# A change to a kernel

A Trainium2 kernel in raw Bass. Each change is traced through the code before it is run; then its result is given, and at the end why.

## The inputs

From the reference program:

~~~python
D_MODEL = 1024
BATCH = 1
SEQ = 256
DEPTH = 2
HEAD_DIM = 64
DIFF_HEADS = 4
DIFF_VDIM = 2 * HEAD_DIM
SB_HEADS = 8
DIFF_WIDTH = DIFF_HEADS * DIFF_VDIM
SB_WIDTH = SB_HEADS * HEAD_DIM
MIX_WIDTH = DIFF_WIDTH + SB_WIDTH
DIFF_QK = DIFF_HEADS * 2 * HEAD_DIM
SB_QK = SB_HEADS * HEAD_DIM
IN_WIDTH = 2 * DIFF_QK + DIFF_WIDTH + 2 * SB_QK + SB_WIDTH
Q_BLOCK = 128
PEER_HEADS = 8
N_KEYS = 128
N_EXPERTS = N_KEYS * N_KEYS
PEER_TOPK = 16
HALF_Q = 128
QUERY_DIM = 2 * HALF_Q
TOKEN_CHUNK = 128
DEEPNORM_ALPHA = (2.0 * DEPTH) ** 0.25
DEEPNORM_BETA = (8.0 * DEPTH) ** -0.25
LN_EPS = 1e-5
RMS_EPS = 1e-5
DH = 64
QBLK = 128
NSA_HEADS = 8
NSA_GROUPS = 2
NSA_R = NSA_HEADS // NSA_GROUPS
L_CMP = 32
D_CMP = 16
CMP_HIDDEN = 128
L_SLC = 64
N_SEL = 8
WINDOW = 512
MLA_HEADS = 4
MLA_NOPE = 64
MLA_ROPE = 32
MLA_V = 64
MLA_Q_LORA = 384
MLA_KV_LORA = 128
ROPE_THETA = 10000.0
FOX_HEADS = 4
XA_HEADS = 4
MEM_LEN = 256
D_FF = 4 * D_MODEL
T5_BUCKETS = 32
T5_MAX_DIST = 128
NEG = -1e30
def setup_inputs(seed=0):
    out = dict(first_inputs(seed))
    for name, value in second_inputs(seed + 1).items():
        if name != "x":
            out[name + "_2"] = value
    return out
def setup_inputs(seed=0):
    import zlib
    import numpy as np
    out = dict(_drawn_inputs(seed))
    spreads = {}
    factors = {'lam_q2': 3.022,
     'subln_g': 4.596,
     'cmp_pe_2': 7.113,
     'mla_q_norm_2': 8.0,
     'mla_kv_norm_2': 8.0}
    for name, (base, spread) in spreads.items():
        noise = np.random.default_rng([zlib.crc32(name.encode()), seed]).standard_normal(out[name].shape)
        drawn = base * np.exp(spread * noise) if base else spread * noise
        out[name] = __import__('jax').numpy.asarray(drawn.astype(out[name].dtype))
    for name, factor in factors.items():
        out[name] = (out[name] * factor).astype(out[name].dtype)
    return out
~~~

## The kernel

This version passes the check below. Parts that the changes do not touch are left out, as marked.

~~~python
import itertools
import math
from contextlib import ExitStack
import numpy as np
import concourse.bass as bass
from concourse import mybir
F32 = mybir.dt.float32
F32R = mybir.dt.float32r
U32 = mybir.dt.uint32
ALU = mybir.AluOpType
ACT = mybir.ActivationFunctionType
AX = mybir.AxisListType
P = 128
SEQ, D = 256, 1024
TT = SEQ // P
KC = D // P
LAYERS = 2
SLOTS = 4
TILE = 2048
NEG = -1e30
ALPHA = (2.0 * LAYERS) ** 0.25
HD = 64
# ... lines 23 to 26 left out
A_KEYS = A_LN1 + 1
A_WQ = A_KEYS + 1
A_EXP = A_WQ + 8
# ... lines 30 to 37 left out
B_GATE = B_CMP + 2
# ... lines 39 to 53 left out
BLK = 16
GATES = SEQ * P // 2
BF16 = mybir.dt.bfloat16
ARENA = GATES + BLK * 512 + 2 * TILE + 2 * KC * SEQ + 2 * (P + 4 * P // 2) * 4
EARLY = 12
# ... lines 59 to 78 left out
class Steps:
    def __init__(self, eng, sem, start, per_layer, layer):
        self.eng, self.sem, self.n = eng, sem, 0
        self.start, self.per_layer, self.layer = start, per_layer, layer
    def after(self, ins):
        self.n += 1
        ins.then_inc(self.sem, 1)
        self.eng.wait_ge(self.sem, self.layer * self.per_layer + (self.start + self.n))
# ... lines 87 to 89 left out
def program(nc, stream, x_in, consts, table, scratch, out):
    ctx = ExitStack()
    with ctx:
        def sb(name, shape, dt=F32):
            return ctx.enter_context(nc.sbuf_tensor(name, shape, dt))
        def sem(name):
            return ctx.enter_context(nc.semaphore(name))
        x = sb("x", [P, TT, D])
        xT = sb("xT", [P, KC, SEQ])
# ... lines 99 to 102 left out
        arena_at = nc.sbuf_base
# ... lines 104 to 115 left out
        ps = [ctx.enter_context(nc.psum_tensor(f"ps{i}", [P, 512], F32)) for i in range(8)]
# ... lines 117 to 125 left out
        x_h, x_l = part("x_h", KC, SEQ), part("x_l", KC, SEQ)
# ... lines 127 to 139 left out
        def room(n, start=None):
            if start is not None:
                at[0] = start
            at[0] += n
            assert at[0] <= ARENA
            return arena[:, at[0] - n:at[0]]
        def slot(k):
            return ring[:, k % SLOTS, :]
        def low_of(k):
            return ring_l[:, k % SLOTS, :]
        def chunks(k):
            return slot(k).rearrange("p (c n) -> p c n", c=KC)
        slot_full = [sem(f"slot_full{s}") for s in range(SLOTS)]
        tile_done = sem("tile_done")
        small_read = sem("small_read")
        loaded = sem("loaded")
        ln_var, ln_std, ln_x = sem("ln_var"), sem("ln_std"), sem("ln_x")
        acc_first, ln_half = sem("acc_first"), sem("ln_half")
        xt_mm, xt_ready = sem("xt_mm"), sem("xt_ready")
        dve_step = sem("dve_step")
        stored = sem("stored")
        PA, PB = A_TILES // SLOTS, B_TILES // SLOTS
        def arrived(eng, block, l, k, i=0):
            base = l * PA if block == 1 else l * PB + LAYERS * PA
            eng.wait_ge(slot_full[k % SLOTS], (base + i + (k // SLOTS + 1)) * 16)
        def finished(eng, block, l, k, i=0):
            base = l * A_TILES if block == 1 else l * B_TILES + LAYERS * A_TILES
            eng.wait_ge(tile_done, base + 4 * i + (k + 2))
        def up_features(w, src, bank):
            for fb in range(2):
                for c in range(KC):
                    last = nc.tensor.matmul(ps[bank][:, fb * SEQ:(fb + 1) * SEQ], w[:, c, fb * P:(fb + 1) * P],
                                            src[:, c, :], start=(c == 0), stop=(c == KC - 1))
            return last
# ... lines 174 to 180 left out
        def up_tokens(w, src, bank, n=256):
# ... lines 182 to 194 left out
        def down_by_tokens(tiles, first, ready=None):
# ... lines 196 to 212 left out
            for which in range(len(tiles)):
                some(1, 1, which).then_inc(tile_done, 1)
        def up_as_turned(pe, m, w, bank, release):
            for fb in range(2):
                for c in range(KC):
                    if fb == 0:
                        pe.wait_ge(xt_ready, 2 * KC * m + (KC + c + 1))
                    if fb == 1 and c == KC // 2:
                        release()
                    last = nc.tensor.matmul(ps[bank][:, fb * SEQ:(fb + 1) * SEQ], w[:, c, fb * P:(fb + 1) * P],
                                            xT[:, c, :], start=(c == 0), stop=(c == KC - 1))
            return last
        def norm_read(pe, n):
            pe.wait_ge(ln_x, n * TT + TT)
            pe.sem_inc(tile_done, 1)
# ... lines 228 to 237 left out
        def act_turned(act, m, tt, first, last, which=None):
            for c in range(first, last):
# ... lines 240 to 247 left out
                ins.then_inc(xt_ready, 1)
        def act_norm(act, n, which, other=None):
# ... lines 250 to 269 left out
        def dve_norm(dve, step, n, block, l, k, added):
# ... lines 271 to 304 left out
            for tt in range(TT):
                nc.vector.tensor_tensor(x[:, tt, :], x[:, tt, :], slot(k)[:, D:2 * D], ALU.add).then_inc(ln_x, 1)
        sc_first = sem("sc_first")
        sc_mm, sm_max, sm_exp, sm_p = sem("sc_mm"), sem("sm_max"), sem("sm_exp"), sem("sm_p")
        pt_mm, pt_ev, pv_mm = sem("pt_mm"), sem("pt_ev"), sem("pv_mm")
# ... lines 310 to 345 left out
        def act_units(act, base, units, fill_out=None, after=None):
            def exps(u):
# ... lines 348 to 350 left out
                klen = units[u]["keys"]
                for m in range(2):
                    last = nc.scalar.activation(E[:, u % 2, m, 0:klen], S[:, u % 2, m, 0:klen], ACT.Exp,
# ... lines 354 to 356 left out
            for u in range(len(units)):
# ... lines 358 to 364 left out
                n, maps = units[u]["keys"] // P, units[u]["turned"]
                nc.scalar.activation(PT[:, u % 2, 0:maps, 0:n, :],
                                     ps[6][:, :].rearrange("p (m k q) -> p m k q", m=2, k=2)[:, 0:maps, 0:n, :],
                                     ACT.Copy).then_inc(pt_ev, 1)
                if after is not None:
                    after(u)
        def dve_units(dve, step, base, units, scale_probs, after=None):
            def bias(u):
                w = units[u]
                klen = w["keys"]
# ... lines 375 to 381 left out
                elif w["minus"] is None:
# ... lines 383 to 385 left out
                else:
                    for m in range(2):
                        last = nc.vector.scalar_tensor_tensor(s[:, m, :], raw[:, m, :], w["minus"][m], w["table"][m],
                                                              ALU.subtract, ALU.add)
# ... lines 390 to 400 left out
        def plain_scale(unit, u, step):
            klen = unit["keys"]
# ... lines 403 to 411 left out
        S = room(1024).rearrange("p (u m k) -> p u m k", u=2, m=2)
# ... lines 413 to 430 left out
        cand = room(TT * 256).rearrange("p (t n) -> p t n", t=TT)
        cand2 = room(TT * 256).rearrange("p (t n) -> p t n", t=TT)
        best = room(TT * P).rearrange("p (t h n) -> p t h n", t=TT, h=8)
        pos = room(TT * P).bitcast(U32).rearrange("p (t h n) -> p t h n", t=TT, h=8)
        half_u = room(2 * P).bitcast(U32).rearrange("p (s h n) -> p s h n", s=2, h=8)
        half_f = room(2 * P).rearrange("p (s h n) -> p s h n", s=2, h=8)
        hot = room(8 * 256).rearrange("p (h n a) -> p h n a", h=8, a=16)
        chosen = room(TT * 3 * P).rearrange("p (t s k) -> p t s k", t=TT, s=3)
        gexp = room(TT * P).rearrange("p (t h n) -> p t h n", t=TT, h=8)
# ... lines 440 to 446 stand in the diff
            sem(n) for n in ("o_copied", "ms_ready", "ms_root", "o_scaled", "ot_mm", "mix_ready"))
        z_mm, z_kept, z_abs, z_exp, z_log, z_fail = (
            sem(n) for n in ("z_mm", "z_kept", "z_abs", "z_exp", "z_log", "z_fail"))
        z_sum, z_exp_in, z_w, z_pv, z_out = (sem(n) for n in ("z_sum", "z_exp_in", "z_w", "z_pv", "z_out"))
        keys_ready, wq_ev, key_mm, key_ev = sem("keys_ready"), sem("wq_ev"), sem("key_mm"), sem("key_ev")
        g_diff, g_exp, chosen_ready, sel_mm, sel_ev = (
            sem(n) for n in ("g_diff", "g_exp", "chosen_ready", "sel_mm", "sel_ev"))
        hot_ready, hot_mm, gate_ev = sem("hot_ready"), sem("hot_mm"), sem("gate_ev")
# ... lines 455 to 460 stand in the diff
            for h in range(4):
                off = 0 if qt else P
                t = alibi[:, h, off:256]
                diff_units.append(dict(keys=P * (qt + 1), qt=qt, h=h, table=[t, t], scale=1.0, minus=None, gate=None,
                                       turned=1))
        def diff_scores(w, m, out):
            part = slice(64 * m, 64 * m + 64)
            return nc.tensor.matmul(out, qk[part, w["h"], w["qt"] * P:(w["qt"] + 1) * P],
                                    qk[part, 4 + w["h"], 0:w["keys"]], start=True, stop=True)
        def diff_values(w, m, pt):
            if m:
                return diff_values.last
            n = w["keys"] // P
# ... lines 474 to 478 left out
        def diff_scale(unit, u, step):
            klen = unit["keys"]
# ... lines 481 to 485 left out
        def tile_chunks(t):
            return t.rearrange("p (c n) -> p c n", c=KC)
        def pe_up(pe, k, s, g, i, j, between=None):
            pe.wait_ge(lo_ready, 2 * s + 8 * i + (2 * j + 2))
            pe.wait_ge(u_act, g + 4 * i + (j + 1))
            uh, ul = tile_chunks(tile_h[:, j % 2, :]), tile_chunks(low_of(k + j))
            for fb in range(2):
                out = ps[4 + j % 2][:, fb * SEQ:(fb + 1) * SEQ]
                f = slice(fb * P, (fb + 1) * P)
                for c in range(KC):
                    nc.tensor.matmul(out, uh[:, c, f], x_h[:, c, :], start=(c == 0), stop=False)
                    nc.tensor.matmul(out, uh[:, c, f], x_l[:, c, :], start=False, stop=False)
                    ins = nc.tensor.matmul(out, ul[:, c, f], x_h[:, c, :], start=False, stop=(c == KC - 1))
                    if c == 2 and between is not None:
                        between(fb)
            ins.then_inc(tile_done, 1)
        def pe_up_block(pe, k, s, g, x_split):
            with pe.Fori(0, BLK // 4) as i:
                pe.wait_ge(xl_ready, x_split + 1)
                for j in range(4):
                    pe_up(pe, k, s, g, i, j)
        def pe_down_block(pe, k, s, g, first, last):
            def add(i, j, opens=False):
# ... lines 509 to 514 left out
                ins.then_inc(tile_done, 1)
            def products(j, b, tt, half, start=False, stop=False):
                t = slice(b * SEQ + tt * P, b * SEQ + (tt + 1) * P)
                wh, wl = w_hl[j % 2][:, 0, t], w_hl[j % 2][:, 1, t]
                out = ps[2 * tt + half][:, :]
                n = slice(b * D + half * 512, b * D + half * 512 + 512)
                vh, vl = tile_h[:, j % 2, n], low_of(k + j)[:, n]
                nc.tensor.matmul(out, wh, vh, start=start, stop=False)
                nc.tensor.matmul(out, wh, vl, start=False, stop=False)
                return nc.tensor.matmul(out, wl, vh, start=False, stop=stop)
            def add_last_two(i):
# ... lines 526 to 536 left out
                for half in range(2):
                    ins = products(2, 1, 1, half)
                    if half:
                        ins.then_inc(tile_done, 1)
# ... lines 541 to 544 left out
                ins.then_inc(tile_done, 1)
# ... lines 546 to 548 left out
            with pe.Fori(1 if first else 0, BLK // 4 - (1 if last else 0)) as i:
# ... lines 550 to 555 left out
        def pe_project(pe, kind, k, s, j, bank):
            pe.wait_ge(lo_ready, 2 * s + (2 * j + 2))
            wh, wl = tile_chunks(tile_h[:, j % 2, :]), tile_chunks(low_of(k + j))
            for a in range(2):
                part = slice(a * P, (a + 1) * P)
                out = ps[bank][:, a * SEQ:(a + 1) * SEQ]
                for c in range(KC):
                    if kind == "features":
                        three = ((wh[:, c, part], x_h[:, c, :]), (wh[:, c, part], x_l[:, c, :]),
                                 (wl[:, c, part], x_h[:, c, :]))
                    else:
                        three = ((x_h[:, c, part], wh[:, c, :]), (x_h[:, c, part], wl[:, c, :]),
                                 (x_l[:, c, part], wh[:, c, :]))
# ... lines 569 to 571 left out
        def act_high_half(act, k, j, hf):
            n = slice(1024 * hf, 1024 * hf + 1024)
            nc.scalar.activation(tile_h[:, j % 2, n], slot(k + j)[:, n], ACT.Copy).then_inc(hi_ready, 1)
        def dve_low_half(dve, k, s, j, hf):
            n = slice(1024 * hf, 1024 * hf + 1024)
            dve.wait_ge(hi_ready, 2 * s + (2 * j + hf + 1))
            nc.vector.tensor_tensor(low_of(k + j)[:, n], slot(k + j)[:, n], tile_h[:, j % 2, n].bitcast(F32),
                                    ALU.subtract).then_inc(lo_ready, 1)
        def act_high(act, block, l, k, i, j):
            arrived(act, block, l, k + j, i)
            finished(act, block, l, k + j - 2, i)
            for hf in range(2):
                n = slice(1024 * hf, 1024 * hf + 1024)
                nc.scalar.activation(tile_h[:, j % 2, n], slot(k + j)[:, n], ACT.Copy).then_inc(hi_ready, 1)
        def act_apply(act, block, l, k, i, j, func):
            finished(act, block, l, k + j, i)
            nc.scalar.activation(hbuf[:, bass.ds(4 * i + j, 1), :].rearrange("p o n -> p (o n)"),
                                 ps[4 + j % 2][:, :], func).then_inc(u_act, 1)
        def act_up_block(act, block, l, k, func, between=None, split=0):
            def part(i, first):
                for j in range(4):
# ... lines 593 to 598 left out
                    act_apply(act, block, l, k, i, j - 1, func)
            part(0, True)
            with act.Fori(1, BLK // 4) as i:
                part(i, False)
        def act_down_block(act, block, l, k, g, func, between=None):
            def part(i, first):
                for j in range(4):
# ... lines 606 to 609 left out
                    nc.scalar.activation(w_hl[j % 2][:, 0, :], hbuf[:, bass.ds(4 * i + j, 1), :].rearrange("p o n -> p (o n)"),
                                         ACT.Copy).then_inc(wh_ready, 1)
                    if first and j == 0:
                        act_apply(act, block, l, k - BLK, BLK // 4 - 1, 3, func)
            part(0, True)
            with act.Fori(1, BLK // 4) as i:
                part(i, False)
        def dve_low(dve, k, s, i, j):
            for hf in range(2):
                n = slice(1024 * hf, 1024 * hf + 1024)
                dve.wait_ge(hi_ready, 2 * s + 8 * i + (2 * j + hf + 1))
                nc.vector.tensor_tensor(low_of(k + j)[:, n], slot(k + j)[:, n], tile_h[:, j % 2, n].bitcast(F32),
                                        ALU.subtract).then_inc(lo_ready, 1)
        def dve_up_block(dve, k, s, between=None):
            with dve.Fori(0, BLK // 4) as i:
# ... lines 625 to 628 left out
        def dve_down_block(dve, k, s, g, factor, gates_built=None):
            with dve.Fori(0, BLK // 4) as i:
                if gates_built is not None:
                    dve.wait_ge(gate_ev, gates_built + 2)
                for j in range(4):
                    h = hbuf[:, bass.ds(4 * i + j, 1), :].rearrange("p o n -> p (o n)")
                    h2 = h.rearrange("p (b t) -> p b t", b=2)
                    dve.wait_ge(u_act, g + 4 * i + (j + 3))
                    nc.vector.tensor_tensor(h2, h2, factor(h2, i, j), ALU.mult).then_inc(u_prod, 1)
                    dve_low(dve, k, s, i, j)
                    dve.wait_ge(wh_ready, g + 4 * i + (j + 1))
                    nc.vector.tensor_tensor(w_hl[j % 2][:, 1, :], h, w_hl[j % 2][:, 0, :].bitcast(F32), ALU.subtract)\
                        .then_inc(u_w, 1)
        def act_split_x(act):
            nc.scalar.activation(x_h[:, :, :], xT[:, :, :], ACT.Copy).then_inc(xh_ready, 1)
        def dve_split_x(dve, n):
# ... lines 645 to 650 stand in the diff
            def small_and_norm_read():
                norm_read(pe, 2 * l)
                pe.wait_ge(small_read, l + 1)
                pe.sem_inc(tile_done, 1)
            arrived(pe, 1, l, A_PROJ)
            up_as_turned(pe, 2 * l, chunks(A_PROJ), 4, small_and_norm_read).then_inc(tile_done, 1)
            pe.wait_ge(xl_ready, 2 * l + 1)
            for j in range(1, 6):
                if j >= 4:
                    pe.wait_ge(proj_ev, l * 12 + (j - 3))
                pe_project(pe, "features" if j < 4 else "tokens", A_PROJ, l * SPLIT_A - 1, j,
                           4 + j % 4).then_inc(tile_done, 1)
            pe.wait_ge(proj_ev, l * 12 + 6)
            def proj_piece(u, part):
                at = 10 * u + 5 * part
                for n, m in (divmod(a, 16) for a in range(at, at + 5)):
                    k = A_PROJ + 6 + n
                    if m == 0:
                        arrived(pe, 1, l, k)
                        if n >= 3:
                            pe.wait_ge(proj_ev, l * 12 + 6 + (n - 2))
                    last = up_piece("features" if n < 4 else "tokens", chunks(k), xT, (7, 2, 3)[n % 3], m, m + 1)
                    if m == 15:
                        last.then_inc(tile_done, 1)
# ... lines 675 to 677 left out
            def sb_scores(h):
                part = slice(64 * (h % 2), 64 * (h % 2) + 64)
                q, kk = 8 + h // 2, 12 + h // 2
                bank = ps[4 + h % 4]
                if h >= 4:
                    pe.wait_ge(z_kept, l * 8 + (h - 3))
                nc.tensor.matmul(bank[:, 0:SEQ], qk[part, kk, 0:P], qk[part, q, :], start=True, stop=True)
                nc.tensor.matmul(bank[:, SEQ:SEQ + P], qk[part, kk, P:SEQ], qk[part, q, P:SEQ],
                                 start=True, stop=True).then_inc(z_mm, 1)
            def sb_sums(h):
# ... lines 688 to 690 left out
                f, bank = sb_l[:, h, :], ps[4 + h % 2]
                nc.tensor.matmul(bank[:, 0:SEQ], tri, f[:, 0:SEQ], start=True, stop=False)
                nc.tensor.matmul(bank[:, P:SEQ], ones, f[:, SEQ:SEQ + P], start=False, stop=True)
                nc.tensor.matmul(bank[:, SEQ:SEQ + P], tri, f[:, SEQ:SEQ + P], start=True,
                                 stop=True).then_inc(z_sum, 1)
            def sb_values(h):
                pe.wait_ge(z_w, l * 8 + (h + 1))
                bank = ps[6 + h // 2 % 2]
                part = slice(64 * (h % 2), 64 * (h % 2) + 64)
                if h % 2 == 0 and h >= 4:
                    pe.wait_ge(z_out, l * 4 + (h // 2 - 1))
                v = slice(512 + 64 * h, 512 + 64 * h + 64)
                w = sb_w[:, h % 2, :]
                nc.tensor.matmul(bank[part, 0:SEQ], vt[:, 0, v], w[:, 0:SEQ], start=True, stop=False)
                nc.tensor.matmul(bank[part, P:SEQ], vt[:, 1, v], w[:, SEQ:SEQ + P], start=False,
                                 stop=True).then_inc(z_pv, 1)
            def out_piece(j, first):
                w = slot(A_WO + j)
# ... lines 709 to 716 left out
            arrived(pe, 1, l, A_PROJ + 11)
            pe.wait_ge(o_copied, l * TT + 1)
            up_tokens(chunks(A_PROJ + 11), xT, 0).then_inc(tile_done, 1)
# ... lines 720 to 729 left out
            for h in range(8):
                if h % 4 == 0:
                    arrived(pe, 1, l, A_WO + h // 4)
                last = out_piece(h // 4, h % 4 * 2)
                if h % 4 == 3:
                    last.then_inc(tile_done, 1)
# ... lines 736 to 739 left out
            arrived(pe, 1, l, A_WO + 2)
            arrived(pe, 1, l, A_WO + 3)
            down_by_tokens([(slot(A_WO + 2), lambda i, tt: mixT[:, 4 + i, tt * P:(tt + 1) * P]),
                            (slot(A_WO + 3), lambda i, tt: mixT[:, 6 + i, tt * P:(tt + 1) * P])], False)
            pe_turn_x(pe, l * 2)
            def norm_and_keys_read():
                norm_read(pe, 2 * l + 1)
                pe.wait_ge(keys_ready, l + 1)
                pe.sem_inc(tile_done, 1)
            def key_scores(h):
                pe.wait_ge(wq_ev, l * 8 + (h + 1))
                if h >= 2:
                    pe.wait_ge(key_ev, l * 8 + (h - 1))
                for tt in range(TT):
                    for s in range(2):
                        hp = 2 * h + s
                        last = nc.tensor.matmul(ps[6 + h % 2][:, (2 * tt + s) * P:(2 * tt + s + 1) * P],
                                                q2[:, hp, tt * P:(tt + 1) * P], keys[:, hp * P:(hp + 1) * P],
# ... lines 758 to 783 stand in the diff
                for c in range(3):
                    last = nc.tensor.transpose(ps[tt][:, c * P:(c + 1) * P], chosen[:, tt, c, :], ident)
                last.then_inc(sel_mm, 1)
            def gate_rows(base, n, b):
                pe.wait_ge(hot_ready, base + n + (b + 1))
                pe.wait_ge(gate_ev, base + n + (b + 1))
                for t in range(8):
                    for g in range(3):
                        last = nc.tensor.matmul(ps[6 + b][:, t * HALF:(t + 1) * HALF], hot_b[b][:, t, :],
                                                hot_a[b][:, g, t, :], start=(g == 0), stop=(g == 2))
                last.then_inc(hot_mm, 1)
            base = l * (2 * GROUPS)
            late = GROUPS // (BLK - EARLY)
            for j in range(EARLY, BLK):
                arrived(pe, 1, l, A_EXP + j)
                pe.wait_ge(u_act, g + (j + 1))
                w = chunks(A_EXP + j)
                for n in range(late):
                    gate_rows(base + (j - EARLY) * late, n - n % 2, n % 2)
                    for m in range(16 * n // late, 16 * (n + 1) // late):
                        fb, c = divmod(m, KC)
                        last = nc.tensor.matmul(ps[4 + j % 2][:, fb * SEQ:(fb + 1) * SEQ], w[:, c, fb * P:(fb + 1) * P],
                                                xT[:, c, :], start=(c == 0), stop=(c == KC - 1))
                last.then_inc(tile_done, 1)
            k = A_EXP
# ... lines 809 to 811 left out
            with pe.Fori(0, BLK // 4) as i:
# ... lines 813 to 819 left out
        def act_block1(act, l):
            act.wait_ge(xt_ready, 4 * KC * l + 2 * KC)
# ... lines 822 to 824 left out
            nc.scalar.activation(elam, lamp, ACT.Exp).then_inc(lam_exp, 1)
            def proj_out(j, bank):
                finished(act, 1, l, A_PROJ + j)
                src = ps[bank][:, :].rearrange("p (a n) -> p a n", a=2)
                n = j % 6
                if n < 4:
                    to = 8 * (j // 6) + 2 * n
                    scale = HD ** -0.5 if n < 2 else 1.0
                    nc.scalar.activation(qk[:, to:to + 2, :], src, ACT.Copy, scale=scale).then_inc(proj_ev, 1)
                else:
                    c = 512 * (j // 6) + (n - 4) * 256
                    nc.scalar.activation(vt[:, :, c:c + 256], src, ACT.Copy).then_inc(proj_ev, 1)
# ... lines 837 to 847 left out
            for tt in range(TT):
                nc.scalar.activation(O[:, tt, :], ps[tt][:, :], ACT.Copy).then_inc(o_copied, 1)
# ... lines 850 to 853 left out
            def sb_out(pair):
                act.wait_ge(z_pv, l * 8 + (2 * pair + 2))
                nc.scalar.activation(mixT[:, 4 + pair, :], ps[6 + pair % 2][:, 0:SEQ], ACT.Copy).then_inc(z_out, 1)
            sb_abs(0)
            for pair in range(4):
# ... lines 859 to 862 left out
                nc.scalar.activation(e, e, ACT.Exp, scale=-1.0).then_inc(z_exp, 1)
# ... lines 864 to 870 left out
            for tt in range(TT):
                act.wait_ge(ot_mm, l * TT + (tt + 1))
                nc.scalar.activation(mixT[:, 0:4, tt * P:(tt + 1) * P],
                                     ps[2 + tt][:, :].rearrange("p (h q) -> p h q", h=4), ACT.Copy,
                                     scale=smA[:, A_SUBG - 256:A_SUBG - 255]).then_inc(mix_ready, 1)
            for h in range(8):
                act.wait_ge(z_exp_in, l * 8 + (h + 1))
                if h >= 2:
                    act.wait_ge(z_pv, l * 8 + (h - 1))
                nc.scalar.activation(sb_w[:, h % 2, :], sb_z[:, h, :], ACT.Exp).then_inc(z_w, 1)
                if h >= 2 and h % 2 == 0:
                    sb_out(h // 2 - 1)
            sb_out(3)
            arrived(act, 1, l, A_KEYS)
            nc.scalar.activation(keys, slot(A_KEYS), ACT.Copy).then_inc(keys_ready, 1)
            act_norm(act, l * 2, 0)
            def queries_out(h):
# ... lines 888 to 910 stand in the diff
                                     ps[tt][:, 0:3 * P].rearrange("p (s t) -> p s t", s=3).unsqueeze(3)
                                     .to_broadcast([P, 3, P, 2]), ACT.Copy).then_inc(sel_ev, 1)
            def gate_out(base, n, at, b):
                act.wait_ge(hot_mm, base + n + (b + 3))
                nc.scalar.activation(arena[:, bass.ds(at, 512)], ps[6 + b][:, :], ACT.Copy).then_inc(gate_ev, 1)
            base = l * (2 * GROUPS)
            late = GROUPS // (BLK - EARLY)
            for j in range(BLK - EARLY):
                with act.Fori(0, late // 2) as i:
                    for b in range(2):
                        gate_out(base + j * late, 2 * i, 1024 * i + (j * late + b) * 512, b)
                if j < BLK - EARLY - 1:
                    act_apply(act, 1, l, A_EXP, (EARLY + j) // 4, (EARLY + j) % 4, ACT.Gelu)
            k, g = A_EXP, l * PAIRS
            act_down_block(act, 1, l, k + BLK, g, ACT.Gelu)
            act_up_block(act, 1, l, k + 2 * BLK, ACT.Gelu)
            act_down_block(act, 1, l, k + 3 * BLK, g + BLK, ACT.Gelu)
# ... lines 928 to 930 left out
            act_up_block(act, 1, l, k + 4 * BLK, ACT.Gelu, second_half)
            act_down_block(act, 1, l, k + 5 * BLK, g + 2 * BLK, ACT.Gelu, second_half)
            act_up_block(act, 1, l, k + 6 * BLK, ACT.Gelu)
            act_down_block(act, 1, l, k + 7 * BLK, g + 3 * BLK, ACT.Gelu)
            act_norm(act, l * 2 + 1, 1)
        def dve_block1(dve, l):
            step = Steps(dve, dve_step, 0, DVE_A, l)
            arrived(dve, 1, l, A_SMALL)
            small = slot(A_SMALL)
            lq = small[:, 0:256].rearrange("p (a b n) -> p a b n", a=2, b=2)
            nc.vector.tensor_copy(smA[:, 0:4], small[:, A_SUBG:A_SUBG + 4])
            dve.wait_ge(xt_ready, 4 * KC * l + 2 * KC)
# ... lines 943 to 948 left out
            dve_split_x(dve, 2 * l)
# ... lines 950 to 952 left out
            step.after(nc.vector.tensor_tensor(neglam, elam[:, 1:2], elam[:, 0:1], ALU.subtract))
            step.after(nc.vector.tensor_tensor(neglam, neglam, smA[:, 1:2], ALU.subtract))
# ... lines 955 to 1032 left out
            for tt in range(TT):
                nc.vector.tensor_copy(topf[:, tt, :, :], topi[:, tt, :, :])
                nc.vector.tensor_tensor(gexp[:, tt, :, :], best[:, tt, :, :],
                                        best[:, tt, :, 0:1].to_broadcast([P, 8, 16]), ALU.subtract).then_inc(g_diff, 1)
            dve.wait_ge(g_diff, l * TT + TT)
            for tt in range(TT):
# ... lines 1039 to 1054 left out
                dve.wait_ge(g_exp, l * TT + (tt + 1))
                step.after(nc.vector.tensor_reduce(gsum, gexp[:, tt, :, :], AX.X, ALU.add))
                step.after(nc.vector.reciprocal(gsum, gsum))
                nc.vector.tensor_tensor(chosen[:, tt, 2, :].rearrange("p (h n) -> p h n", h=8), gexp[:, tt, :, :],
# ... lines 1059 to 1078 left out
            for tt in range(TT):
                t = slice(tt * P, (tt + 1) * P)
                g = ps[tt][:, 2 * P:3 * P]
                dve.wait_ge(sel_ev, l * TT + (tt + 1))
                g2 = g.unsqueeze(2).to_broadcast([P, P, 2])
                nc.vector.tensor_tensor(left[:, tt, :], g, selT[:, 2, t, 0], ALU.subtract)
                step.after(nc.vector.tensor_tensor(selT[:, 3, t, :], g2, selT[:, 2, t, :], ALU.subtract))
                step.after(nc.vector.tensor_tensor(selT[:, 4, t, :], left[:, tt, :].unsqueeze(2).to_broadcast([P, P, 2]),
                                                   selT[:, 3, t, :], ALU.subtract))
            carry_wait()
            base = l * (2 * GROUPS)
            with dve.Fori(0, GROUPS // 2) as i:
# ... lines 1091 to 1097 stand in the diff
            dve_up_block(dve, k + 2 * BLK, s + BLK)
            dve_down_block(dve, k + 3 * BLK, s + 2 * BLK, g + BLK, gate(2 * BLK))
            def second_half(i, j):
                for b in range(2):
                    if j == 0:
                        finished(dve, 1, l, k + 4 * BLK + b - 2)
                    one_hot(1, base + GROUPS, 8 * i + 2 * j, 64 * i + (16 * j + 8 * b), b)
            dve_up_block(dve, k + 4 * BLK, s + 3 * BLK, second_half)
            dve_down_block(dve, k + 5 * BLK, s + 4 * BLK, g + 2 * BLK, gate(0), base + 2 * GROUPS)
            dve_up_block(dve, k + 6 * BLK, s + 5 * BLK)
# ... lines 1108 to 1124 left out
        smB = room(TILE)
# ... lines 1126 to 1148 left out
        assert at[0] <= GATES + BLK * 512
        oT = room(8 * SEQ, GATES + BLK * 512).rearrange("p (b n) -> p b n", b=8)
        sq = room(TT * 512).rearrange("p (t n) -> p t n", t=TT)
        merged = room(8 * SEQ, GATES + BLK * 512 + 2 * TILE).rearrange("p (b n) -> p b n", b=8)
# ... lines 1153 to 1157 left out
        b_ev, b_rms, b_root, b_scaled, c_mm, c_ev = (
            sem(n) for n in ("b_ev", "b_rms", "b_root", "b_scaled", "c_mm", "c_ev"))
        q_mm, kv_mm, kv_ev, mla_ready, mt_mm, mt_ev = (
            sem(n) for n in ("q_mm", "kv_mm", "kv_ev", "mla_ready", "mt_mm", "mt_ev"))
        xb_ready, hid_act, kc_mm, kc_ev = sem("xb_ready"), sem("hid_act"), sem("kc_mm"), sem("kc_ev")
        f_y, f_log, f_ready, f_mm, f_cum = (sem(n) for n in ("f_y", "f_log", "f_ready", "f_mm", "f_cum"))
        g_sig, cs_mm, cs_max, cs_exp, cs_p, ct_mm, ct_ev = (
            sem(n) for n in ("g_sig", "cs_mm", "cs_max", "cs_exp", "cs_p", "ct_mm", "ct_ev"))
        ob_ev, sig_ready, br_used, fill_ev = (sem(n) for n in ("ob_ev", "sig_ready", "br_used", "fill_ev"))
        x_ev, xo_ev = sem("x_ev"), sem("xo_ev")
        t_mm, t_ev, t_out, t_in, t_flip, t_ready = (
            sem(n) for n in ("t_mm", "t_ev", "t_out", "t_in", "t_flip", "t_ready"))
# ... lines 1170 to 1178 left out
        def unit(kind, pair, qt, **more):
            n = P * (qt + 1)
            off = 0 if qt else P
            u = dict(kind=kind, pair=pair, qt=qt, keys=n, scale=1.0, minus=None, gate=None,
# ... lines 1183 to 1206 left out
                return nc.tensor.matmul(out, nq[part, pair, q], k[part, pair // 2, 0:w["keys"]], start=True, stop=True)
            if kind == "mla":
                h = 2 * pair + m
                return nc.tensor.matmul(out, mqT[0:96, h, q], mkT[0:96, h, 0:w["keys"]], start=True, stop=True)
# ... lines 1211 to 1213 left out
            nc.tensor.matmul(out, fq[part, pair, q], fk[part, pair, 0:w["keys"]], start=True, stop=False)
            last = nc.tensor.matmul(out, lfb[:, 0, h, :], cum[:, 0:w["keys"]], start=False, stop=(qt == 0))
# ... lines 1216 to 1218 left out
        def b_values(w, m, pt):
# ... lines 1220 to 1223 left out
            if kind in (1, 2):
                bank, v = pair, (lambda kt: vsw[:, kt, (kind - 1) * P + (pair // 2) * HD:][:, 0:HD])
            elif kind == "mla":
                bank, col, v = pair, col + SEQ, (lambda kt: mv2[:, kt, h, :])
            elif kind == "fox":
                bank, col, v = 2 + pair, col + SEQ, (lambda kt: fv[:, kt, h * HD:(h + 1) * HD])
            else:
                bank, v = pair, (lambda kt: xv[:, kt, h * HD:(h + 1) * HD])
# ... lines 1232 to 1241 left out
        def pe_block2(pe, l):
            norm = 2 * LAYERS + 3 * l
            def small_and_norm_read():
                norm_read(pe, norm)
                pe.wait_ge(small_read, LAYERS + l + 1)
                pe.sem_inc(tile_done, 1)
            arrived(pe, 2, l, B_PROJ)
            up_as_turned(pe, norm, chunks(B_PROJ), 4, small_and_norm_read).then_inc(tile_done, 1)
            pe.wait_ge(xl_ready, 2 * LAYERS + 2 * l + 1)
            for j in range(1, 11):
                if j >= 4:
                    pe.wait_ge(b_ev, l * 12 + (j - 3))
                pe_project(pe, "features" if j < 7 else "tokens", B_PROJ, LAYERS * SPLIT_A + l * SPLIT_B - 1, j, 4 + j % 4).then_inc(tile_done, 1)
            arrived(pe, 2, l, B_PROJ + 11)
            pe.wait_ge(b_ev, l * 12 + 8)
            up_tokens(chunks(B_PROJ + 11), xT, 7, 64).then_inc(tile_done, 1)
            pe.wait_ge(b_ev, l * 12 + 12)
            arrived(pe, 2, l, B_PAD)
            pe.sem_inc(tile_done, 1)
            pe.wait_ge(xb_ready, l + 1)
            for j in range(2):
# ... lines 1263 to 1268 left out
                last.then_inc(tile_done, 1)
# ... lines 1270 to 1321 left out
            def gate_run(at, count):
                for n, m in (divmod(a, 16) for a in range(at, at + count)):
                    c, fb = divmod(m, 2)
# ... lines 1325 to 1328 left out
                    wh, wl = tile_chunks(tile_h[:, n % 2, :]), tile_chunks(low_of(B_GATE + n))
# ... lines 1330 to 1335 left out
                    if m == 15:
                        last.then_inc(tile_done, 1)
# ... lines 1338 to 1345 left out
            for i in range(4):
# ... lines 1347 to 1357 left out
                last.then_inc(tile_done, 1)
            pe.wait_ge(br_used, l * 4 + 3)
            for j in range(2):
                arrived(pe, 2, l, B_MIX + j)
                down(slot(B_MIX + j), lambda i, tt: merged[:, 2 * j + i, tt * P:(tt + 1) * P], j == 0,
                     False).then_inc(tile_done, 1)
# ... lines 1364 to 1370 left out
            up_features(chunks(B_XK), chunks(B_MEM), 7).then_inc(tile_done, 1)
            pe_turn_x(pe, norm, [0])
            arrived(pe, 2, l, B_XV)
            up_tokens(chunks(B_XV), chunks(B_MEM), 0).then_inc(tile_done, 2)
# ... lines 1375 to 1377 left out
            up_as_turned(pe, norm + 1, chunks(B_XQ), 4, lambda: norm_read(pe, norm + 1)).then_inc(tile_done, 1)
# ... lines 1379 to 1386 left out
            pe.wait_ge(u_act, g + 1)
            up_as_turned(pe, norm + 2, chunks(B_MLP), 4, lambda: norm_read(pe, norm + 2)).then_inc(tile_done, 1)
            pe.wait_ge(xl_ready, 2 * LAYERS + 2 * l + 2)
# ... lines 1390 to 1397 left out
        def act_block2(act, l):
            dests = [nq[:, 0:2, :], nq[:, 2:4, :], kvc, ks, kw, fq, fk, vsw, fv, cqkv[:, :, 0:256], cqkv[:, :, 256:512],
                     misc]
            act.wait_ge(xt_ready, 6 * KC * l + (4 * LAYERS + 2) * KC)
# ... lines 1402 to 1422 left out
            nc.scalar.activation(fe, fa, ACT.Exp, scale=-1.0).then_inc(f_log, 1)
# ... lines 1424 to 1431 left out
            nc.scalar.activation(kcT[:, 0:2 * N_CMP], ps[6][:, 0:2 * N_CMP], ACT.Copy).then_inc(kc_ev, 1)
            nc.scalar.activation(vc[0:N_CMP, :], ps[7][0:N_CMP, 0:P], ACT.Copy).then_inc(kc_ev, 1)
            def gate_high(q):
                n, hf = divmod(q, 2)
# ... lines 1436 to 1440 left out
            for tt in range(TT):
# ... lines 1442 to 1444 left out
                nc.scalar.activation(mv2[:, tt, :, :], kv[:, :, HD:2 * HD], ACT.Copy).then_inc(kv_ev, 1)
            for tt in range(TT):
                act.wait_ge(cs_max, l * 2 + (tt + 1))
                s = cS[:, tt, :, 0:CN[tt]]
                nc.scalar.activation(s, s, ACT.Exp).then_inc(cs_exp, 1)
# ... lines 1450 to 1455 left out
            for tt in range(TT):
                for g in range(2):
                    act.wait_ge(ct_mm, l * 4 + (2 * tt + g + 1))
                    nc.scalar.activation(PcT[0:CN[tt], tt, 4 * g:4 * g + 4, :],
                                         ps[4 + 2 * tt + g][0:CN[tt], :].rearrange("p (h q) -> p h q", h=4),
                                         ACT.Copy).then_inc(ct_ev, 1)
            def gate_out(n):
                finished(act, 2, l, B_GATE + n)
                nc.scalar.activation(sig[:, n // 3, n % 3, :], ps[7][:, :], ACT.Copy).then_inc(fill_ev, 1)
            def heads_out(b):
                act.wait_ge(pv_mm, done_b + l * UNITS_B + (20, 20, 22, 24)[b])
                nc.scalar.activation(oT[:, 2 * b:2 * b + 2, :], ps[b][:, :].rearrange("p (a n) -> p a n", a=2),
                                     ACT.Copy).then_inc(ob_ev, 1)
# ... lines 1469 to 1487 left out
            def memory_out(i):
                finished(act, 2, l, (B_XK, B_XV)[i])
                nc.scalar.activation((xk, xv)[i], ps[(7, 0)[i]][:, :].rearrange("p (a n) -> p a n", a=2),
                                     ACT.Copy).then_inc(x_ev, 1)
# ... lines 1492 to 1497 left out
            for b in range(2):
                nc.scalar.activation(xo[:, b, :], ps[b][:, 0:SEQ], ACT.Copy).then_inc(xo_ev, 1)
            act_norm(act, norm + 1, 1)
            act.wait_ge(xt_ready, 2 * KC * norm + 6 * KC)
# ... lines 1502 to 1505 left out
        def dve_block2(dve, l):
            step = Steps(dve, dve_step, LAYERS * DVE_A, DVE_B, l)
            arrived(dve, 2, l, B_SMALL)
            dve.wait_ge(xt_ready, 6 * KC * l + (4 * LAYERS + 2) * KC)
# ... lines 1510 to 1557 left out
            for tt in range(TT):
# ... lines 1559 to 1575 left out
                nc.vector.tensor_tensor(q[:, :, HD:HD + 16], rt[:, 0, :, :], rt[:, 1, :, :], ALU.subtract)
                nc.vector.tensor_tensor(q[:, :, HD + 16:HD + 32], rt[:, 2, :, :], rt[:, 3, :, :], ALU.add)
                nc.vector.tensor_tensor(rk[:, tt, 0:16], rt[:, 4, 0, :], rt[:, 4, 1, :], ALU.subtract)
# ... lines 1579 to 1582 left out
            for tt in range(TT):
# ... lines 1584 to 1593 left out
                nc.vector.tensor_tensor(s, s, cmax[:, tt, :].unsqueeze(2).to_broadcast([P, 8, n]), ALU.subtract)\
# ... lines 1595 to 1606 left out
            gs = LAYERS * SPLIT_A + l * SPLIT_B + PROJ_B
            def gate_low(q):
                dve_low_half(dve, B_GATE, gs, q // 2, q % 2)
            def low_after(u):
# ... lines 1611 to 1613 left out
                elif u <= 19:
# ... lines 1615 to 1618 left out
            for i in range(4):
                finished(dve, 2, l, B_BR + i)
# ... lines 1621 to 1627 left out
            norm = 2 * LAYERS + 3 * l
# ... lines 1629 to 1631 left out
            dve_split_x(dve, 2 * LAYERS + 2 * l + 1)
            g, s = LAYERS * PAIRS + l * MLP_PAIRS, LAYERS * SPLIT_A + l * SPLIT_B - 1 + PROJ_B + GATE_B
            for j in range(1, 4):
                dve_low(dve, B_MLP, s, 0, j)
            with dve.Fori(1, BLK // 4) as i:
# ... lines 1637 to 1641 left out
        band_at = GATES + BLK * 512 + 2 * TILE
        band_in = arena[:, band_at:band_at + TILE]
        all_norms = 2 * LAYERS + 3 * LAYERS
        block = ctx.enter_context(nc.Block())
        @block.sync
        def _(sp):
# ... lines 1648 to 1650 left out
            for s in range(SLOTS):
                sp.dma_start(slot(s), stream[s, :, :]).then_inc(slot_full[s], 16)
            with sp.Fori(1, ALL_TILES // SLOTS) as g:
                for s in range(SLOTS):
                    sp.wait_ge(tile_done, 4 * g + (s - 2))
                    sp.dma_start(slot(s), stream[bass.ds(4 * g + s, 1), :, :].rearrange("o p n -> p (o n)"))\
                        .then_inc(slot_full[s], 16)
            for tt in range(TT):
                sp.wait_ge(ln_x, all_norms * TT + (tt + 1))
                sp.dma_start(out[tt * P:(tt + 1) * P, :], x[:, tt, :]).then_inc(stored, 16)
            sp.wait_ge(stored, 16 * TT)
        @block.gpsimd
        def _(pool):
            pool.wait_ge(t_ev, 1)
# ... lines 1665 to 1670 stand in the diff
        def _(act):
            act.sem_inc(u_act, 2)
            act.sem_inc(gate_ev, 2)
            act.wait_ge(t_mm, 1)
            nc.scalar.activation(bd[0:8, :], ps[0][0:8, 0:384], ACT.Copy).then_inc(t_ev, 1)
            for tt in range(TT):
                act_turned(act, 0, tt, 0, KC)
            with act.Fori(0, LAYERS) as l:
                act_block1(act, l)
            with act.Fori(0, LAYERS) as l:
                act_block2(act, l)
        @block.vector
        def _(dve):
# ... lines 1684 to 1687 left out
            with dve.Fori(0, LAYERS) as l:
# ... lines 1689 to 1695 left out
            with dve.Fori(0, LAYERS) as l:
                dve_block2(dve, l)
        @block.tensor
        def _(pe):
# ... lines 1700 to 1704 left out
            with pe.Fori(0, LAYERS) as l:
# ... lines 1706 to 1712 left out
            with pe.Fori(0, LAYERS) as l:
# ... lines 1714 to 1738 left out
    for tt in range(TT):
# ... lines 1740 to 1751 left out
def up_tiles(w):
    n = w.shape[1] // 256
    return w.reshape(KC, P, n, 256).transpose(2, 1, 0, 3).reshape(n, P, TILE)
def down_tiles(w):
    n = w.shape[0] // 256
    return w.reshape(n, 2, P, D).transpose(0, 2, 1, 3).reshape(n, P, TILE)
def blocked(out, up, dn):
# ... lines 1759 to 1838 left out
~~~

## The check

Each version is built for the chip and then run in the instruction-level simulator with its race detector on. The run must end, and the outputs must be finite and agree with the reference within bounds. A version can fail by a data race, a semaphore race, a deadlock, NaN or inf, wrong values, a read of memory that it has not written, or a refusal by the build. The simulator fills memory that was never written with NaN and refuses most reads of bytes that still belong to an earlier tile.

## Change 1, to the kernel above

~~~diff
--- before.py
+++ after.py
@@ -440,7 +440,7 @@
         gsum = room(8)
         left = room(TT * P).rearrange("p (t n) -> p t n", t=TT)
         assert at[0] <= GATES
-        keys = room(TILE, GATES + BLK * 512)
+        keys = room(TILE, GATES + BLK * 512 + 2 * TILE + 2 * KC * SEQ)
         proj_ev = sem("proj_ev")
         lam_sum, lam_exp = sem("lam_sum"), sem("lam_exp")
         o_copied, ms_ready, ms_root, o_scaled, ot_mm, mix_ready = (
@@ -455,6 +455,13 @@
         u_act, u_prod, wh_ready, u_w = sem("u_act"), sem("u_prod"), sem("wh_ready"), sem("u_w")
         hi_ready, lo_ready, xh_ready, xl_ready = sem("hi_ready"), sem("lo_ready"), sem("xh_ready"), sem("xl_ready")
         hot_rows = sem("hot_rows")
+        eh_ready, el_ready = sem("eh_ready"), sem("el_ready")
+        FIRST_WQ = 2
+        AHEAD = 8 - FIRST_WQ + EARLY
+        early_h = [nc.alloc_sbuf_tensor_at(f"early_h{b}", [P, TILE], F32R,
+                                           offset=arena_at + 4 * (GATES + BLK * 512 + (b - 1) * TILE)) for b in range(3)]
+        def early_tile(n):
+            return (A_WQ + FIRST_WQ + n) if n < 8 - FIRST_WQ else (A_EXP + n - (8 - FIRST_WQ))
         alibi = cs[:, CONST["alibi"]].rearrange("p (h k) -> p h k", h=4)
         diff_units = []
         for qt in range(TT):
@@ -645,6 +652,37 @@
             dve.wait_ge(xh_ready, n + 1)
             nc.vector.tensor_tensor(x_l[:, :, :], xT[:, :, :], x_h[:, :, :].bitcast(F32), ALU.subtract)\
                 .then_inc(xl_ready, 1)
+        def pe_early(pe, l, n, bank):
+            k = early_tile(n)
+            wh, wl = tile_chunks(early_h[n % 3][:, :]), tile_chunks(low_of(k))
+            for fb in range(2):
+                out, f = ps[bank][:, fb * SEQ:(fb + 1) * SEQ], slice(fb * P, (fb + 1) * P)
+                for c in range(KC):
+                    if c % 4 == 0 and fb == 0:
+                        pe.wait_ge(el_ready, l * (2 * AHEAD) + (2 * n + c // 4 + 1))
+                    nc.tensor.matmul(out, wh[:, c, f], x_h[:, c, :], start=(c == 0), stop=False)
+                    nc.tensor.matmul(out, wh[:, c, f], x_l[:, c, :], start=False, stop=False)
+                    last = nc.tensor.matmul(out, wl[:, c, f], x_h[:, c, :], start=False, stop=(c == KC - 1))
+            last.then_inc(tile_done, 1)
+        def act_early_high(act, l, n):
+            k = early_tile(n)
+            arrived(act, 1, l, k)
+            if n >= 3:
+                finished(act, 1, l, early_tile(n - 3))
+            for hf in range(2):
+                part = slice(1024 * hf, 1024 * hf + 1024)
+                nc.scalar.activation(early_h[n % 3][:, part], slot(k)[:, part], ACT.Copy).then_inc(eh_ready, 1)
+        def pool_early_lows(pool, l):
+            pool.wait_ge(xh_ready, 2 * l + 2)
+            nc.gpsimd.tensor_tensor(x_l[:, :, :], xT[:, :, :], x_h[:, :, :].bitcast(F32), ALU.subtract)\
+                .then_inc(xl_ready, 1)
+            for n in range(AHEAD):
+                k = early_tile(n)
+                for hf in range(2):
+                    part = slice(1024 * hf, 1024 * hf + 1024)
+                    pool.wait_ge(eh_ready, l * (2 * AHEAD) + (2 * n + hf + 1))
+                    nc.gpsimd.tensor_tensor(low_of(k)[:, part], slot(k)[:, part], early_h[n % 3][:, part].bitcast(F32),
+                                            ALU.subtract).then_inc(el_ready, 1)
         GROUPS = SEQ // 8
         GROUPS_PER_UP = GROUPS // BLK
         def pe_block1(pe, l):
@@ -758,26 +796,28 @@
                                                 start=True, stop=True)
                 last.then_inc(key_mm, 1)
             for h in range(8):
-                arrived(pe, 1, l, A_WQ + h)
+                if h == FIRST_WQ:
+                    pe.wait_ge(xl_ready, 2 * l + 2)
                 if h >= 2:
                     pe.wait_ge(wq_ev, l * 8 + (h - 1))
-                up = up_features(chunks(A_WQ + h), xT, 4 + h % 2) if h else \
-                    up_as_turned(pe, 2 * l + 1, chunks(A_WQ), 4, norm_and_keys_read)
-                up.then_inc(tile_done, 1)
-                if h:
+                if h >= FIRST_WQ:
+                    pe_early(pe, l, h - FIRST_WQ, 4 + h % 2)
+                else:
+                    arrived(pe, 1, l, A_WQ + h)
+                    up = up_features(chunks(A_WQ + h), xT, 4 + h % 2) if h else \
+                        up_as_turned(pe, 2 * l + 1, chunks(A_WQ), 4, norm_and_keys_read)
+                    up.then_inc(tile_done, 1)
+                if h < 3:
+                    key_scores(h)
+                elif h > 3:
                     key_scores(h - 1)
             key_scores(7)
             g = l * PAIRS
             s = l * SPLIT_A + PROJ_A
-            def plain_up(i, j):
-                k = A_EXP + j
-                arrived(pe, 1, l, k, i)
-                pe.wait_ge(u_act, g + 4 * i + (j + 1))
-                up_features(chunks(k), xT, 4 + j % 2).then_inc(tile_done, 1)
-            with pe.Fori(0, EARLY // 4) as i:
-                pe.wait_ge(wq_ev, l * 8 + 8)
-                for j in range(4):
-                    plain_up(i, j)
+            pe.wait_ge(wq_ev, l * 8 + 8)
+            for j in range(EARLY):
+                pe.wait_ge(u_act, g + (j + 1))
+                pe_early(pe, l, 8 - FIRST_WQ + j, 4 + j % 2)
             pe.wait_ge(key_ev, l * 8 + 8)
             for tt in range(TT):
                 pe.wait_ge(chosen_ready, l * TT + (tt + 1))
@@ -888,23 +928,30 @@
                 finished(act, 1, l, A_WQ + h)
                 nc.scalar.activation(q2[:, 2 * h:2 * h + 2, :], ps[4 + h % 2][:, :].rearrange("p (a n) -> p a n", a=2),
                                      ACT.Copy).then_inc(wq_ev, 1)
-            queries_out(0)
-            for h in range(8):
-                if h < 7:
-                    queries_out(h + 1)
+            def scores_out(h):
                 act.wait_ge(key_mm, l * 8 + (h + 1))
                 nc.scalar.activation(sc[:, :, 2 * h:2 * h + 2, :],
                                      ps[6 + h % 2][:, :].rearrange("p (t s n) -> p t s n", t=TT, s=2),
                                      ACT.Copy).then_inc(key_ev, 1)
             act_split_x(act)
-            with act.Fori(0, 2) as i:
-                for j in range(4):
-                    act_apply(act, 1, l, A_EXP, i, j, ACT.Gelu)
-            for tt in range(TT):
-                act.wait_ge(g_diff, l * TT + (tt + 1))
-                nc.scalar.activation(gexp[:, tt, :, :], gexp[:, tt, :, :], ACT.Exp).then_inc(g_exp, 1)
-            for j in range(EARLY - 8):
-                act_apply(act, 1, l, A_EXP, 2, j, ACT.Gelu)
+            act_early_high(act, l, 0)
+            for h in range(8):
+                if h >= 1:
+                    act_early_high(act, l, h)
+                queries_out(h)
+                if h < 3:
+                    scores_out(h)
+                elif h > 3:
+                    scores_out(h - 1)
+            scores_out(7)
+            for j in range(EARLY):
+                if 8 + j < AHEAD:
+                    act_early_high(act, l, 8 + j)
+                act_apply(act, 1, l, A_EXP, j // 4, j % 4, ACT.Gelu)
+                if j == EARLY - 3:
+                    for tt in range(TT):
+                        act.wait_ge(g_diff, l * TT + (tt + 1))
+                        nc.scalar.activation(gexp[:, tt, :, :], gexp[:, tt, :, :], ACT.Exp).then_inc(g_exp, 1)
             for tt in range(TT):
                 act.wait_ge(sel_mm, l * TT + (tt + 1))
                 nc.scalar.activation(selT[:, 0:3, tt * P:(tt + 1) * P, :],
@@ -1091,7 +1138,6 @@
                 for b in range(2):
                     one_hot(0, base, 2 * i, 16 * i + 8 * b, b)
             k, g, s = A_EXP, l * PAIRS, l * SPLIT_A + PROJ_A
-            dve_split_x(dve, 2 * l + 1)
             def gate(first):
                 return lambda h, i, j: gates[:, :, bass.ds(8 * i + (first + 2 * j), 2)].rearrange("p t b -> p b t")
             dve_down_block(dve, k + BLK, s, g, gate(0), base + GROUPS)
@@ -1665,6 +1711,8 @@
             pool.dma_start(scratch[:, :], bd[0:8, :]).then_inc(t_out, 16)
             pool.wait_ge(t_out, 16)
             band = bass.AP(tensor=scratch.tensor, offset=0, ap=[[1, P], [384, 8], [1, 256]])
+            for l in range(LAYERS):
+                pool_early_lows(pool, l)
             pool.wait_ge(tile_done, (LAYERS - 1) * A_TILES + (A_EXP + 7 * BLK + 1))
             pool.dma_start(band_in.rearrange("p (h k) -> p h k", h=8), band).then_inc(t_in, 16)
         @block.scalar
~~~

### Trace

1. The hunks in order.
   - `keys` moves from arena word `GATES + BLK * 512` to that plus `2 * TILE + 2 * KC * SEQ`.
   - New semaphores `eh_ready` and `el_ready`. New F32R buffers `early_h0..2` are placed by offset at `GATES + BLK*512 + (b-1)*TILE`.
   - New `pe_early`, `act_early_high`, `pool_early_lows`.
   - PE: query tiles 2..7 and expert tiles 0..11 become three-term products. It adds a wait `xl_ready >= 2l+2`, and `key_scores` calls shift by one from h=3.
   - ACT: `act_split_x` moves ahead of all query evacuation. Early highs interleave, and the gexp `Exp` moves to j=9.
   - DVE: the second `dve_split_x` goes. Pool does it instead, before the band DMA.

2. `keys` placement. GATES = 256*128/2 = 16384, BLK*512 = 8192, 2*TILE = 4096, 2*KC*SEQ = 4096. The new start is 32768 and the end 34816. ARENA = 32768 + 2*(128+256)*4 = 35840, so the assert in `room` holds. The last 3072 words have the size of the one-hot buffers. Could a one-hot write land on keys still being read? DVE's one-hot work for this layer follows its top-k, fed by `key_ev`, which follows the `key_mm` increments of the last key reads. The names of that area's tenants are in omitted lines; nothing printed conflicts.

3. `early_h` placement. b=0 is words 22528..24575, which are hbuf blocks 12..15 if hbuf starts at GATES, as the arena layout suggests. b=1 and b=2 are the two `tile_h` halves. Could `act_apply` hit b=0 while PE reads it? Early `act_apply` writes blocks 0..11 only. Block 12 is written after `finished(... EARLY + 0)`, and PE completes matmuls in program order, so the last b=0 tile (n=15) has been read. The arena range is clear on this point.

4. Reuse in the rotation. n=3 writes `early_h[0]` after `finished(early_tile(0))`, tile A_WQ+2. n=9 waits for n=6 (A_EXP+0), and n=17 waits for n=14 (A_EXP+8). Each wait is the completion of PE's last read. For `low_of(k)`, Pool waits on `eh_ready`, raised after ACT's `arrived(k)`; the stream refills that slot only after tile k-4 was counted. Pool's write therefore follows PE's read of the old low half.

5. Counts. AHEAD = 8-2+12 = 18 and each tile raises `eh_ready` twice, so 36 per layer. Pool waits 36l+1 .. 36l+36; PE waits `el_ready` 2n+1 at c=0 and 2n+2 at c=4. Half 0 holds 1024 words, four chunks of 256, which matches c=0..3. Operands: Pool touches only SBUF here, and PE's products use F32R halves. These agree.

6. Deadlock. ACT h=0 needs `arrived(A_WQ+2)`, whose slot needs tile A_LN1 counted. That count is given by `norm_and_keys_read` inside PE's tile A_WQ, before any new wait. At h=3 ACT waits for A_WQ+2; PE produces it after `wq_ev` 8l+1, `xl_ready` and Pool's lows for n=0, all earlier work. At h=4 PE needs `wq_ev` 8l+3, then runs `key_scores(3)`, and ACT does `queries_out(4)` then `scores_out(3)`. For j=9, `g_diff` depends on scores already evacuated. Each wait is met by earlier work.

7. `xl_ready` now has two producers. DVE gives 2l+1 and Pool 2l+2. Pool waits `xh_ready >= 2l+2`, which ACT reaches only after the projections that needed 2l+1. The next DVE increment needs the next layer. The values have one producer each.

8. The moved split. ACT's printed order is now:
   `act_norm(act, l * 2, 0)`, the two definitions, then `act_split_x(act)`, which is `nc.scalar.activation(x_h[:, :, :], xT[:, :, :], ACT.Copy)`.
   Which line makes the xT writes complete first? `act_turned` raises `xt_ready` for the turned chunks of xT, and `act_norm` is what brings the next set. Before the change, ACT first ran `queries_out(0)`, whose `finished(act, 1, l, A_WQ + h)` waits for PE's tile. PE had waited `xt_ready` through `2 * KC * m + (KC + c + 1)` for c=7, so all xT writes were finished. The new order puts that wait after the split.

9. Could `act_norm` itself end with such a wait? Its body is partly left out. The other callers give the evidence. Block 2 writes `act_norm(act, norm + 1, 1)` followed by `act.wait_ge(xt_ready, 2 * KC * norm + 6 * KC)`. With 16 increments initially and 16 per norm, norms 0..norm+1 total 16*(norm+2)+16 = 16*norm+48, exactly 6*KC beyond 2*KC*norm. It is thus a wait for the norm just issued. Block 1 opens with `xt_ready >= 32l+16`, likewise everything just turned. Block 2's wait would be idle if `act_norm` ended completed.

10. Does ACT's own order close it? The Trainium skill's VectorE page says that leaving a pipeline to drain does not make a same-engine read-after-write safe, and gives a ScalarE accumulator read stale by the next op as a measured case. FIFO issue is not completion. For l=0, norm 0 brings `xt_ready` to 32. The split needs 32, yet no printed ACT wait asks for 32 before it; the last waits inside the norm can only concern PE's transposes in PSUM, not ACT's final copy into xT. The final chunk's xT write and the whole-tensor read are unordered. The same holds at l=1 for 64.

11. Remaining places. The WAR of x_h against the projection matmuls is closed by `proj_out`'s `finished`. The band DMA on Pool follows both layers of lows and still waits on `tile_done`. gexp `Exp` still waits on `g_diff`.

12. Weighing: rotation, counts and progress hold. The one open access is the split's read of xT straight after ACT's own turn of xT, where the intervening wait was moved behind it. It is present in both layers on every schedule, and a detector that demands semaphores on one engine would meet it first. The remaining doubt is the omitted tail of `act_norm`. The forecast is a data race on xT.

Verdict before the run: it fails with a data race (chance of passing: 17 in 100).

### Result

The version failed with a data race.

~~~text
RaceCondition: Single-core race (core 0)
READ(xT) without proper synchronization with prior op WRITE(xT) which is Activation instruction #103, but this READ is only synchronized with Activation instructions through #102.
Prior Instruction I-572 : ACT Activation out=[dt.float32@xT_set+1536:[[2048, 128], [1, 128]]] in=[dt.float32@ps5_set+256:[[512, 128], [1, 128]], dt.float32@gb_set+14:[[48, 128], [1, 1]], dt.float32@gb_set+6:[[48, 128], [1, 1]], 0] func=ActivationFunctionType.Identity  update:S[xt_ready]++1
Current Instruction I-588 : ACT Activation out=[dt.float32r@x_h_51_set:[[2048, 128], [1, 2048]]] in=[dt.float32@xT_set:[[2048, 128], [1, 2048]], 0, 1, 0] func=ActivationFunctionType.Copy  update:S[xh_ready]++1
~~~

## Trying a fix

Steps 8 and 10 found this fault: the message's `READ(xT)`, I-588, is the moved split, and I-572, ACT instruction #103, is a turn-back write into xT at +1536. Before the split, ACT must wait for all 32l+32 `xt_ready` increments.

~~~diff
--- before.py
+++ after.py
@@ -934,4 +934,5 @@
                                      ps[6 + h % 2][:, :].rearrange("p (t s n) -> p t s n", t=TT, s=2),
                                      ACT.Copy).then_inc(key_ev, 1)
+            act.wait_ge(xt_ready, 4 * KC * l + 4 * KC)
             act_split_x(act)
             act_early_high(act, l, 0)
~~~

With KC = 8 the wait asks for 32l+32, the total after norm 2l, and the same total that PE's `up_as_turned` needs at c=7. All those increments come from ACT's earlier instructions, so it cannot deadlock, and the next ones follow it. Pool's read of xT inherits the order through `xh_ready`. The remaining risk is a conflict behind the race, most likely in the left-out tenants of the words where `keys` now lies. Chance of passing: 85 in 100.

The patched version passed the check.

The run confirms that waiting for 32l+32 orders the split after ACT's writes to xT, and that no further fault shows in the check; the patched version was not run on a chip. The patch cures the fault and keeps every part of the change. It gives up only the chance for ACT to start the split before its own last turn completes. By the reasoning of step 8, placing the split after `queries_out(0)` would order it too, but would take back part of the move; that was not run.

## Why change 1 failed

A read on an engine needs a semaphore wait that covers, directly or through another engine, that engine's own earlier writes of the bytes it reads, or an explicit drain of that engine between them; issue order is not completion. The message applies this rule to ACT, and the Trainium skill's VectorE page supports it. Before the change, PE's wait inside tile A_WQ, seen by ACT through `queries_out(0)`, protected the split. That page also says that one intervening DVE op removed the staleness; whether this bulk ACT read would go stale on a chip is unclear.

The trace in hindsight. The forecast was right. Step 8 decided it, with step 10 supplying the rule and step 9 the count 16*norm+48. Step 1 is false: "`key_scores` calls shift by one from h=3". The new code calls `key_scores(h)` for h=0, 1 and 2, none at h=3, and `key_scores(h - 1)` from h=4 as before; scores 0 to 2 move one tile earlier. Step 10 named the final chunk; the message names chunk 6 of the first token tile, and as the read is synchronized only through #102, the later turn writes are unordered as well. The result settles the doubt over the omitted tail of `act_norm`: no sufficient wait there. Steps 2 and 3 rested on left-out layouts of the one-hot buffers, hbuf and `tile_h`; the patched version passed with those placements.

To carry over. When a read is moved earlier on an engine past a wait on another engine's result, check whether that wait was the only thing proving the reading engine's own earlier writes complete, and count the semaphore value it implied.
